# A change to a kernel

A Trainium2 kernel in Tile. Each change is traced through the code before it is run; then its result is given, and at the end why.

## The inputs

From the reference program:

~~~python
D_MODEL = 1024
BATCH = 1
SEQ = 512
DEPTH = 2
N_A_LAYERS = DEPTH // 2
N_B_LAYERS = DEPTH - N_A_LAYERS
N_DENSE_FFN = (DEPTH + 1) // 2
N_MOE_FFN = DEPTH // 2
S5_GROUP = 16
S5_GROUPS = D_MODEL // S5_GROUP
S5_STATE = 64
S5_DT_MIN = 1e-3
S5_DT_MAX = 1e-1
MLA_HEADS = 8
QK_NOPE = 128
QK_ROPE = 64
V_DIM = 128
Q_LORA = 256
KV_LORA = 128
ROPE_THETA = 10000.0
Q_BLOCK = 128
FFN_DIM = 2816
N_EXPERTS = 8
TOP_K = 2
EXPERT_DIM = 3584
ROUTE_BLOCK = 128
ALPHA = (2.0 * DEPTH) ** 0.25
BETA = (8.0 * DEPTH) ** -0.25
LN_EPS = 1e-5
RMS_EPS = 1e-6
kernel_name = 'yoco_s5_mla_moe_deepnorm'
~~~

The reference program's inputs, by name, type and shape:

~~~text
x: float32 [1, 512, 1024]
s5_lam_re: float32 [1, 64, 64]
s5_lam_im: float32 [1, 64, 64]
s5_log_step: float32 [1, 64]
s5_b_re: float32 [1, 64, 64, 16]
s5_b_im: float32 [1, 64, 64, 16]
s5_c_re: float32 [1, 64, 16, 64]
s5_c_im: float32 [1, 64, 16, 64]
s5_d: float32 [1, 1024]
s5_w_glu: float32 [1, 1024, 2048]
mla_q_w_a: float32 [1, 1024, 256]
mla_q_norm: float32 [1, 256]
mla_q_w_b: float32 [1, 256, 1536]
mla_o_w: float32 [1, 1024, 1024]
kv_w_a: float32 [1024, 192]
kv_norm: float32 [128]
kv_w_b: float32 [128, 2048]
ffn_w_in: float32 [1, 1024, 5632]
ffn_w_out: float32 [1, 2816, 1024]
moe_router: float32 [1, 1024, 8]
moe_w_in: float32 [1, 8, 1024, 7168]
moe_w_out: float32 [1, 8, 3584, 1024]
ln_g: float32 [2, 2, 1024]
ln_b: float32 [2, 2, 1024]
~~~

## The kernel

This version passes the check below. Parts that the changes do not touch are left out, as marked.

~~~python
import math
from contextlib import ExitStack
import concourse.bass as bass
import concourse.tile as tile
from concourse import mybir
F = mybir.dt.float32
R = mybir.dt.float32r
H = mybir.dt.float16
I32 = mybir.dt.int32
AF = mybir.ActivationFunctionType
OP = mybir.AluOpType
AX = mybir.AxisListType
D = 1024
KD = 8
SEQ = 512
TT = 4
G, NP, GC = 64, 64, 16
# ... lines 18 to 25 left out
NCH = ED // CH
# ... lines 27 to 44 left out
    def __getitem__(self, key):
        k = key[1]
        if isinstance(k, slice):
            return self.t[k.start // 4][(key[0], slice(k.start % 4, k.start % 4 + k.stop - k.start)) + key[2:]]
        return self.t[k // 4][(key[0], k % 4) + key[2:]]
class Stream:
    def __init__(self, k, chunks):
# ... lines 52 to 61 stand in the diff
            self.raw[i] = dst
            self.loaded += 1
    def convert(self, upto, alloc=None, eng=None, scale=None):
        nc = self.k.nc
        eng = eng or nc.vector
        while self.split < min(upto, len(self.chunks)):
            i = self.split
            self.load(i + 1)
            n = max(c[2] for c in self.chunks[i])
            raw = self.raw.pop(i)[:, :n]
            if alloc:
                hi, lo = (t[:, :n] for t in alloc())
            else:
                w = self.k.wp.tile([128, 2, 2048], R, name="wf", tag="wf", bufs=2)
                hi, lo = w[:, 0, :n], w[:, 1, :n]
            parts = len(scale) if scale else 1
            for j in range(parts):
                c = slice(j * n // parts, (j + 1) * n // parts)
                if scale:
                    nc.scalar.activation(hi[:, c], raw[:, c], AF.Copy, scale=scale[j])
                    nc.vector.scalar_tensor_tensor(lo[:, c], raw[:, c], scale[j], hi[:, c].bitcast(F), op0=OP.mult,
                                                   op1=OP.subtract)
                else:
                    nc.scalar.activation(hi[:, c], raw[:, c], AF.Copy)
                    eng.tensor_sub(lo[:, c], raw[:, c], hi[:, c].bitcast(F))
            self.out[i] = (hi, lo)
# ... lines 88 to 94 stand in the diff
        self.tc, self.nc, self.A, self.out = tc, tc.nc, A, out
        self.dev = dev or {}
        self.pools = []
    def pool(self, name, side, **kw):
        p = self.tc.alloc_tile_pool(name=name, bufs=1, side=side, **kw)
        self.pools.append(p)
        return p
# ... lines 102 to 105 left out
    def dump(self, name, ap):
        if name in self.dev.get("dump", {}):
            self.nc.sync.dma_start(self.dev["dump"][name], ap)
    def consts(self):
# ... lines 110 to 113 left out
        self.ident = p.tile([128, 128], F, name="ident")
        nc.vector.tensor_scalar(self.ident, jp, 0.0, None, op0=OP.is_equal)
        self.identr = p.tile([128, 128], R, name="identr")
        nc.vector.tensor_scalar(self.identr, jp, 0.0, None, op0=OP.is_equal)
# ... lines 118 to 121 left out
        self.before = p.tile([128, 128], H, name="before")
        nc.vector.tensor_scalar(self.before, jp, 0.0, None, op0=OP.is_gt)
# ... lines 124 to 128 left out
    def rsqrt(self, vs, mul, add):
# ... lines 130 to 136 left out
        for _ in range(3):
            if n == 1:
                for v, h, y, t in w:
                    V.scalar_tensor_tensor(t, y, y, h, op0=OP.mult, op1=OP.mult)
            else:
                for v, h, y, t in w:
                    V.tensor_mul(t, y, y)
                for v, h, y, t in w:
                    V.tensor_mul(t, t, h)
# ... lines 146 to 156 stand in the diff
        m = self.ln_sq(x, sums)
        yield
        self.ln_norm([m])
        yield
        self.ln_gb(x)
        yield
    def ln_sq(self, x, sums):
# ... lines 164 to 166 left out
        if sums.shape[1] == 2:
            V.tensor_scalar(nm, sums[:, 0:1], sums[:, 1:2], -1.0 / D, op0=OP.add, op1=OP.mult)
        else:
            V.tensor_reduce(nm, sums, axis=AX.X, op=OP.add)
            V.tensor_scalar(nm, nm, -1.0 / D, None, op0=OP.mult)
# ... lines 172 to 174 left out
    def ln_norm(self, ms):
        nc = self.nc
        rs = self.rsqrt([ss for _, _, ss in ms], 1.0 / D, 1e-5)
        nbs = [self.small([128, 1], "ln_nb") for _ in ms]
        for (x, nm, ss), r, nb in zip(ms, rs, nbs):
            nc.vector.tensor_mul(nb, nm, r)
        for (x, nm, ss), r, nb in zip(ms, rs, nbs):
            nc.scalar.activation(x, x, AF.Identity, scale=r, bias=nb)
    def ln_gb(self, x, cut=LNS):
        nc = self.nc
        g, b = self.gb[:, 0], self.gb[:, 1]
        for eng, c in ((nc.vector, slice(0, cut)), (nc.gpsimd, slice(cut, D))):
            eng.tensor_mul(x[:, c], x[:, c], g[:, c])
            eng.tensor_add(x[:, c], x[:, c], b[:, c])
    def bank(self, name="ps"):
        return self.ps.tile([128, 512], F, name=name, tag="ps", bufs=8)
    def transpose_tt(self, src, tt):
        nc = self.nc
        for hf in range(2):
            p = self.bank()
            for i in range(4):
                k = hf * 4 + i
                nc.tensor.transpose(p[:, i * 128:(i + 1) * 128], src[:, k * 128:(k + 1) * 128], self.ident)
            pv = p.rearrange("p (k t) -> p k t", k=4)
# ... lines 199 to 204 stand in the diff
        mm(out, lh, rl, start=False, stop=False, **kw)
        mm(out, ll, rh, start=False, stop=last, **kw)
    def glu_chunks(self):
        w = self.A["s5_w_glu"][0].rearrange("(k g r c) (v n) -> k r g c v n", k=4, r=2, c=GC, v=2)
        return [[(w[kp, r, :, :, v, q * 256:(q + 1) * 256], o + v * 256, o + (v + 1) * 256, None)
                 for kp in (k2, k2 + 1) for r in range(2) for v in range(2) for o in ((kp - k2) * 1024 + r * 512,)]
                for q in range(4) for k2 in (0, 2)]
    def glu_mms(self, acc, tt, kp, w):
        ts = slice(tt * 128, (tt + 1) * 128)
        for j in range(2):
            k = 2 * kp + j
            o = k % 4 * 512
            self.mm3(acc, self.xh[:, k, ts], self.xl[:, k, ts], w[0][:, o:o + 512], w[1][:, o:o + 512], k == 0, k == KD - 1)
    def glu_quarter(self, q, st, before=None):
# ... lines 219 to 225 stand in the diff
                self.glu_mms(acc[tt], tt, kp, w)
# ... lines 227 to 255 stand in the diff
        nc.scalar.activation(sg, acc[:, 256:], AF.Sigmoid)
        nc.vector.tensor_mul(sg, acc[:, :256], sg)
        x = self.X[:, tt, q * 256:(q + 1) * 256]
        nc.vector.scalar_tensor_tensor(x, x, ALPHA, sg, op0=OP.mult, op1=OP.add, accum_out=self.lsum[:, tt, q:q + 1])
    def ffn_chunks(self):
        w = self.A["ffn_w_in"][0].rearrange("(k p) (v f) -> p k v f", p=128, v=2)
        c = []
        for f in range(NF):
            c.append([(w[:, :, v, f * 128:(f + 1) * 128], v * 1024, (v + 1) * 1024,
                       lambda d: d.rearrange("p (k f) -> p k f", k=KD)) for v in range(2)])
        w = self.A["ffn_w_out"][0].rearrange("(f p) d -> p f d", p=128)
        for f in range(0, NF, 2):
            c.append([(w[:, f:f + 2], 0, 2048, lambda d: d.rearrange("p (f d) -> p f d", f=2))])
        return c
    def ffn_in(self, st, first):
# ... lines 271 to 276 stand in the diff
        for f in range(2, NF):
            self.ffn_f(f, st.get(self.c_ffn + f), 0, 512)
    def ffn_f(self, f, w, t0, t1):
        nc = self.nc
        wh, wl = w
        n = t1 - t0
        pg, pu = self.bank()[:, :n], self.bank()[:, :n]
        for v, p in enumerate((pg, pu)):
            for k in range(KD):
                c = slice(v * 1024 + k * 128, v * 1024 + (k + 1) * 128)
                self.mm3(p, wh[:, c], wl[:, c], self.xh[:, k, t0:t1], self.xl[:, k, t0:t1], k == 0, k == KD - 1)
# ... lines 288 to 290 left out
        if f // 2 not in self.h:
            h = self.slot("ffh", low=f // 2 >= 9).rearrange("p (a f t) -> p a f t", a=2, f=2)
            self.h[f // 2] = (h[:, 0], h[:, 1])
        hh, hl = (h[:, f % 2, t0:t1] for h in self.h[f // 2])
        nc.scalar.activation(hh, sg, AF.Copy)
        nc.vector.tensor_sub(hl, sg, hh.bitcast(F))
    def slot(self, name, dtype=R, low=False):
        shape = [128, 4096 if dtype == H else 2048]
# ... lines 299 to 304 stand in the diff
        for c in range(nchunk - 2):
            w = st.get(self.c_ffn + NF + c)
            h = self.h.pop(c)
            for tt in range(TT):
                self.out_mms(acc[tt], h, tt, w, c == 0, False)
        w = [st.get(self.c_ffn + NF + c, c == nchunk - 2) for c in (nchunk - 2, nchunk - 1)]
        hs = [self.h.pop(c) for c in (nchunk - 2, nchunk - 1)]
        for tt in range(TT):
            for i in range(2):
                self.out_mms(acc[tt], hs[i], tt, w[i], False, i == 1)
            yield acc[tt]
    def out_mms(self, acc, a, tt, w, first, last):
        ts = slice(tt * 128, (tt + 1) * 128)
        for k in range(2):
            for hf in range(2):
                s = slice(k * D + hf * 512, k * D + (hf + 1) * 512)
                self.mm3(acc[hf], a[0][:, k, ts], a[1][:, k, ts], w[0][:, s], w[1][:, s], first and k == 0, last and k == 1)
    def residual(self, tt, acc):
        sums = self.small([128, 2], "res_s")
        for hf in range(2):
            x = self.X[:, tt, hf * 512:(hf + 1) * 512]
            self.nc.vector.scalar_tensor_tensor(x, x, ALPHA, acc[hf], op0=OP.mult, op1=OP.add,
                                                accum_out=sums[:, hf:hf + 1])
        return self.ln(self.X[:, tt], sums)
    def mla_chunks(self):
# ... lines 330 to 332 left out
        for kk in range(2):
            c.append([(wk[:, 4 * kk:4 * kk + 4], 0, 768, lambda d: d.rearrange("p (k n) -> p k n", k=4)),
                      (wq[:, 4 * kk:4 * kk + 4], 768, 1792, lambda d: d.rearrange("p (k n) -> p k n", k=4))])
        wb = self.A["mla_q_w_b"][0].rearrange("(k p) (h n) -> p k h n", p=128, n=192)
        c.append([(wb[:, k, :, 128:192], k * 512, (k + 1) * 512, lambda d: d.rearrange("p (h n) -> p h n", n=64))
                  for k in range(2)])
        c.append([(wb[:, k, :, 0:128], k * 1024, (k + 1) * 1024, lambda d: d.rearrange("p (h n) -> p h n", n=128))
                  for k in range(2)])
        w = self.A["kv_w_b"].rearrange("p (h v n) -> p h v n", h=HEADS, v=2)
        for v in range(2):
            c.append([(w[:, :, v], 0, 1024, lambda d: d.rearrange("p (h n) -> p h n", h=HEADS))])
        w = self.A["mla_o_w"][0].rearrange("(f p) d -> p f d", p=128)
        for f in range(0, HEADS, 2):
            c.append([(w[:, f:f + 2], 0, 2048, lambda d: d.rearrange("p (f d) -> p f d", f=2))])
        return c
    def mla_setup(self):
# ... lines 349 to 354 left out
        nc.sync.dma_start(self.gq[:, 0:2], bass.AP(tensor=q.tensor, offset=q.offset, ap=[[1, 128], [128, 2]]))
        kvn = self.A["kv_norm"]
        nc.sync.dma_start(self.gq[:, 2:3], bass.AP(tensor=kvn.tensor, offset=kvn.offset, ap=[[1, 128], [1, 1]]))
        nc.gpsimd.tensor_scalar(self.gq[:, 0:2], self.gq[:, 0:2], 1.0 / math.sqrt(192.0), None, op0=OP.mult)
        view = lambda t: t.rearrange("p (k t) -> p k t", k=4)
        self.ch, self.cl = view(self.slot("ch")), view(self.slot("cl"))
        self.qa = [view(self.slot("qa")) for _ in range(2)]
        self.nt = self.slot("nt", F)
        self.rq = [self.slot("rq", F, low=True) for _ in range(2)]
    def mla_a(self, tt, wa):
        nc = self.nc
        p = self.bank()
        ts = slice(tt * 128, (tt + 1) * 128)
        for k in range(KD):
            for c0, c1, n, base in ((0, 192, 192, 0), (192, 448, 256, 768)):
                wh, wl = wa[k // 4]
                o = base + (k % 4) * n
                self.mm3(p[:, c0:c1], self.xh[:, k, ts], self.xl[:, k, ts], wh[:, o:o + n], wl[:, o:o + n],
# ... lines 373 to 377 left out
        nc.scalar.activation(self.junk[:, :128], p[:, :128], AF.Square, scale=128.0 ** -0.5, accum_out=ss[:, 0:1])
        nc.scalar.activation(self.junk[:, :256], p[:, 192:448], AF.Square, scale=1.0 / 16.0, accum_out=ss[:, 1:2])
        nc.scalar.activation(kr[:, 0], p[:, 128:192].rearrange("p (v n) -> p v n", v=2), AF.Copy)
# ... lines 381 to 385 left out
        cos = self.cs[:, tt, 0, None, :].to_broadcast([128, 2, 32])
        sw = bass.AP(tensor=k2.tensor, offset=k2.offset + 32, ap=[k2.ap[0], [-32, 2], [1, 32]])
# ... lines 388 to 393 left out
    def mla_a2(self, tt, n4):
        nc = self.nc
        ts = slice(tt * 128, (tt + 1) * 128)
        p = self.bank()
        for i in range(4):
            nc.tensor.transpose(p[:, i * 128:(i + 1) * 128], n4[:, i * 128:(i + 1) * 128], self.ident)
        pv = p.rearrange("p (k t) -> p k t", k=4)
        nc.scalar.activation(self.ch[:, :, ts], pv, AF.Copy)
        nc.vector.tensor_sub(self.cl[:, :, ts], pv, self.ch[:, :, ts].bitcast(F))
    def mla_rope_q(self, tt, w):
        nc = self.nc
        wh, wl = w
        ts = slice(tt * 128, (tt + 1) * 128)
        p = self.bank()
        for k in range(2):
            self.mm3(p, self.ch[:, k, ts], self.cl[:, k, ts], wh[:, k * 512:(k + 1) * 512],
                     wl[:, k * 512:(k + 1) * 512], k == 0, k == 1)
# ... lines 411 to 415 left out
        cos = self.cs[:, tt, 0, None, :].to_broadcast([128, 2, 32])[:, None].to_broadcast([128, HEADS, 2, 32])
        sin = self.cs[:, tt, 1:3][:, None].to_broadcast([128, HEADS, 2, 32])
        sw = bass.AP(tensor=p4.tensor, offset=p4.offset + 32, ap=[p4.ap[0], [64, HEADS], [-32, 2], [1, 32]])
# ... lines 419 to 422 left out
        nc.scalar.activation(qs[:, :, 0].bitcast(R), q3, AF.Copy)
        P.tensor_sub(qs[:, :, 1], q3, qs[:, :, 0])
    def mla_rope_t(self, tt):
        nc = self.nc
        ts = slice(tt * 128, (tt + 1) * 128)
        for hf in range(2):
            pt = self.bank()
            for i in range(4):
                o = 1024 + (hf * 4 + i) * 128
                nc.tensor.transpose(pt[:, i * 128:(i + 1) * 128], self.rq[tt % 2][:, o:o + 128], self.ident)
            nc.scalar.activation(self.qa[hf][:, :, ts], pt.rearrange("p (h t) -> p h t", h=4), AF.Copy)
    def mla_v(self, hg, dst, w):
        nc = self.nc
        vh, vl = (d.rearrange("p (t n) -> p t n", t=TT) for d in dst)
        hs = slice(hg * 512, hg * 512 + 512)
        for tt in range(TT):
            ts = slice(tt * 128, (tt + 1) * 128)
            p = self.bank()
            self.mm3(p, self.ch[:, 2, ts], self.cl[:, 2, ts], w[0][:, hs], w[1][:, hs], True, True)
            nc.scalar.activation(vh[:, tt], p, AF.Copy)
            nc.vector.tensor_sub(vl[:, tt], p, vh[:, tt].bitcast(F))
        self.v[hg] = (vh, vl)
    def mla_qk(self, h, wq, wk):
        nc = self.nc
        out = self.slot("qk").rearrange("p (a t) -> p a t", a=4)
        p = [self.bank() for _ in range(2)]
# ... lines 449 to 453 left out
        for i in range(2):
            nc.scalar.activation(out[:, 2 * i], p[i], AF.Copy)
            nc.vector.tensor_sub(out[:, 2 * i + 1], p[i], out[:, 2 * i].bitcast(F))
        return out
    def mla_scores(self, h, qb, qk):
# ... lines 459 to 461 left out
        p = self.bank()
        mm = nc.tensor.matmul
        qa = self.qa[h // 4][:, h % 4, qs]
        self.mm3(p[:, :n], qk[:, 0, qs], qk[:, 1, qs], qk[:, 2, :n], qk[:, 3, :n], True, False)
        mm(p[:, qs], self.identr, self.maskr, start=False, stop=False, skip_group_check=True)
        mm(p[:, :n], qa, self.ch[:, 3, :n], start=False, stop=False)
        mm(p[:, :n], qa, self.cl[:, 3, :n], start=False, stop=True)
        return p
    def mla_soft(self, qb, p):
# ... lines 471 to 473 left out
        nc.vector.tensor_reduce(nm, p[:, :n], axis=AX.X, op=OP.max, negate=True)
# ... lines 475 to 481 left out
        if qb == 3:
            nc.scalar.activation(e, e, AF.Copy, scale=r)
        elif qb == 2:
            nc.vector.tensor_scalar(e, e, r, None, op0=OP.mult)
        else:
            nc.gpsimd.tensor_mul(e, e, r.to_broadcast([128, n]))
        yield False
    def mla_pt(self, qb):
        nc = self.nc
        p = self.bank()
        for kb in range(qb + 1):
            ks = slice(kb * 128, (kb + 1) * 128)
            nc.tensor.transpose(p[:, ks], self.e[qb][:, ks], self.ident)
# ... lines 495 to 497 left out
        nc.scalar.activation(hi, pv, AF.Copy)
        return lambda: nc.vector.tensor_sub(lo, pv, hi.bitcast(F))
    def mla_pv(self, h):
        nc = self.nc
        vh, vl = self.v[h // 4]
        hs = slice((h % 4) * 128, (h % 4 + 1) * 128)
        ph, pl = (t.rearrange("p (k t) -> p k t", k=4) for t in self.pt)
        p = self.bank()
        mm = nc.tensor.matmul
        mm(p, vh[:, 0, hs], ph[:, 0], start=True, stop=False)
        for kb in range(1, 4):
            s = slice(kb * 128, 512)
            self.mm3(p[:, s], vh[:, kb, hs], vl[:, kb, hs], ph[:, kb, s], pl[:, kb, s], False, False,
                     skip_group_check=True)
        mm(p, vh[:, 0, hs], pl[:, 0], start=False, stop=False)
        mm(p, vl[:, 0, hs], ph[:, 0], start=False, stop=True)
        nc.scalar.activation(self.xh[:, h], p, AF.Copy)
        nc.vector.tensor_sub(self.xl[:, h], p, self.xh[:, h].bitcast(F))
    def mla(self, st):
        nc = self.nc
        c0 = self.c_mla
        X = self.X
        ln = []
        for tt, acc in enumerate(self.ffn_out(st)):
            ln.append(self.residual(tt, acc))
            next(ln[tt])
            if tt:
                next(ln[tt - 1])
            next(ln[tt])
            if tt in (0, 1):
                st.convert(c0 + 1 + tt, alloc=lambda: (self.slot("wah"), self.slot("wal")), eng=nc.gpsimd)
            if tt == 2:
                self.transpose_tt(X[:, 0], 0)
        self.tp.release()
        self.mla_setup()
        wa = [st.out.pop(c0 + i) for i in range(2)]
        self.transpose_tt(X[:, 1], 1)
        next(ln[3])
        self.load_gb(1, 0)
# ... lines 537 to 539 left out
        def a2(tt):
            self.mla_a2(tt, n4.pop(tt))
        a(0)
        self.transpose_tt(X[:, 2], 2)
        a(1)
        st.convert(c0 + 3, scale=[self.gq[:, k:k + 1] for k in range(2)])
        wr = st.out.pop(c0 + 2)
        a2(0)
        self.transpose_tt(X[:, 3], 3)
# ... lines 549 to 553 left out
        self.dump("x2", X)
        st.convert(c0 + 4, scale=[self.gq[:, k:k + 1] for k in range(2)])
        wq = st.out.pop(c0 + 3)
# ... lines 557 to 561 left out
        st.load(c0 + 6)
        def halves(low):
            t = self.slot("wkv", low=low)
            return t[:, :1024], t[:, 1024:]
        skv = [self.gq[:, 2:3]]
        st.convert(c0 + 5, alloc=lambda: halves(False), scale=skv)
        st.convert(c0 + 6, alloc=lambda: halves(False), scale=skv)
        wk, wv = st.out.pop(c0 + 4), st.out.pop(c0 + 5)
# ... lines 570 to 572 left out
        del wr
# ... lines 574 to 577 left out
        self.mla_v(0, [self.big.tile([128, 2048], R, name="v0", tag="r8", bufs=6) for _ in range(2)], wv)
        self.mla_v(1, [self.slot("v1") for _ in range(2)], wv)
        del wv
        self.mla_rope_t(3)
        self.rq = None
        self.pt = [self.slot("pt", low=True) for _ in range(2)]
        ep = self.pool("softmax", "left")
        self.e = [ep.tile([128, (qb + 1) * 128], F, name=f"e{qb}") for qb in range(TT)]
        st.load(c0 + 8)
        soft = []
        for h in range(HEADS + 1):
            if h == HEADS:
                wq = wk = qk = self.qa = self.ch = self.cl = None
            for qb in range(TT):
                if h:
                    low = self.mla_pt(qb)
                soft = [m for m in soft if next(m)]
                if h:
                    low()
                if h < HEADS:
                    soft.append(self.mla_soft(qb, self.mla_scores(h, qb, qk)))
                    next(soft[-1])
# ... lines 600 to 621 left out
        for tt in range(TT):
# ... lines 623 to 630 left out
            ln = self.residual(tt, acc)
# ... lines 632 to 721 left out
        for tt in range(TT):
# ... lines 723 to 751 left out
        for tt in range(TT):
# ... lines 753 to 808 left out
        for tt in range(TT):
# ... lines 810 to 857 left out
    def moe_conv(self, i, part):
# ... lines 859 to 861 left out
        raw = self.mraw.pop((i, part))
# ... lines 863 to 869 left out
        nc.scalar.activation(hi, raw, AF.Copy, scale=WS)
        self.mlo.append((3 * i + part, lo, raw, hi))
    def moe_lo(self):
        if self.mlo:
            n, lo, raw, hi = self.mlo.pop(0)
# ... lines 875 to 888 left out
        sg = self.hp.tile([128, max(CAPS)], F, name="hs", tag="hs", bufs=3)[:, :cap]
# ... lines 890 to 897 left out
    def moe_out(self, i):
# ... lines 899 to 906 left out
        for ft in range(2):
            hh, hl = self.mh.pop((i, ft))
            first, last = c == 0 and ft == 0, c == NCH - 1 and ft == 1
# ... lines 910 to 955 left out
        for tt in range(TT):
# ... lines 957 to 963 left out
        for tt in range(TT):
# ... lines 965 to 972 left out
        for _ in range(2):
# ... lines 974 to 976 left out
    def moe(self, late):
# ... lines 978 to 995 left out
        at = [0] * len(PLAN)
        rows = []
# ... lines 998 to 1073 left out
        for tt in range(TT):
# ... lines 1075 to 1084 left out
    def general(self, flag):
# ... lines 1086 to 1089 left out
        with tc.If(reg > 0):
# ... lines 1091 to 1100 left out
            for e in range(NE):
                wi = self.A["moe_w_in"][0, e].rearrange("(k p) (v f) -> p k v f", p=128, v=2)
                wo = self.A["moe_w_out"][0, e].rearrange("(f p) d -> p f d", p=128)
                with tc.For_i(0, ED // 128, 1) as f:
# ... lines 1105 to 1108 left out
                    nc.sync.dma_start(w2, wo[:, bass.ds(f, 1)].rearrange("p o d -> p (o d)"))
                    b = [ps.tile([128, 512], F, name="gp", tag="gp", bufs=6) for _ in range(2)]
# ... lines 1111 to 1123 left out
            for tt in range(TT):
                sums = self.small([128, 1], "fin_s")
                V.tensor_reduce(sums, acc[:, tt], axis=AX.X, op=OP.add)
                list(self.ln(acc[:, tt], sums))
# ... lines 1128 to 1130 left out
    def s5_loads(self):
        nc = self.nc
        A = self.A
        p = self.r2
        self.b = p.tile([128, 2, 32, GC], F, name="b")
        self.prm_in = p.tile([96, 128], F, name="prm_in")
        self.ls = p.tile([96, 2], F, name="ls")
        pair = lambda a: a[0].rearrange("(g r) p -> g (r p)", r=2)
        nc.sync.dma_start(self.ls[64:96], A["s5_log_step"][0].rearrange("(g r) -> g r", r=2))
        nc.scalar.dma_start(self.prm_in[0:32], pair(A["s5_lam_re"]))
        nc.sync.dma_start(self.prm_in[32:64], pair(A["s5_lam_im"]))
# ... lines 1142 to 1145 left out
        self.bz = self.big.tile([128, 2 * 16 * 64 + GC], F, name="s5_bz", tag="r8", bufs=6)
        nc.gpsimd.memset(self.bz, 0.0)
        self.cin = self.big.tile([128, 2048], F, name="cin", tag="r8", bufs=6).rearrange(
            "q (i k r p) -> q i k r p", i=2, k=8, r=2)
        for i, n in enumerate(("s5_c_re", "s5_c_im")):
            src = A[n][0].rearrange("g c p -> (g c) p").rearrange("(k q) p -> q k p", q=128)
            for r in range(2):
                nc.sync.dma_start(self.cin[:, i, :, r], src)
        x = A["x"][0].rearrange("(j t) d -> j t d", t=L)
        self.xj = []
        for q in range(2):
# ... lines 1157 to 1159 left out
            self.xj.append(t)
    def s5_tile(self, name, shape=(128, 32), dtype=F):
        return self.r2.tile(list(shape), dtype, name="s5_" + name)
    def s5_params(self):
        nc = self.nc
        V = nc.vector
        T = self.s5_tile
        MAGIC = 12582912.0
        V.tensor_copy(self.prm_in[64:96].rearrange("p (r s) -> p r s", r=2),
                      self.ls[64:96, :, None].to_broadcast([32, 2, 64]))
        ps = self.bank()
        nc.tensor.transpose(ps[:, :96], self.prm_in, self.ident[:96, :96])
        prm = T("prm", (128, 3, 32))
        V.tensor_copy(prm, ps[:, :96].rearrange("p (a g) -> p a g", a=3))
        lr, li, ls = prm[:, 0], prm[:, 1], prm[:, 2]
        def expm1(x, nm):
            c, n, r, q, s, e = (T(nm + str(i)) for i in range(6))
# ... lines 1177 to 1190 left out
        th = T("th")
        V.tensor_mul(th, li, dt)
        k = T("k")
# ... lines 1194 to 1198 left out
        w = self.w = T("w", (128, 4, 32))
        sh = T("sh")
        nc.scalar.activation(w[:, 2], th, AF.Sin)
        nc.scalar.activation(sh, th, AF.Sin, scale=0.5)
        a = T("a")
        V.tensor_mul(a, lr, dt)
        em1, mag = expm1(a, "em")
        cm1 = T("cm1")
# ... lines 1207 to 1209 left out
        P = self.pw = self.r1.tile([128, 3, 4, 32], F, name="s5_pw")
        m1 = T("m1")
# ... lines 1212 to 1215 left out
        t = T("t", (128, 2, 32))
        den = T("den", (128, 2, 32))
# ... lines 1218 to 1220 left out
        f = T("f", (128, 4, 32))
# ... lines 1222 to 1231 left out
        for i in range(3):
# ... lines 1233 to 1238 left out
            V.tensor_scalar(P[:, i, 1::2], P[:, i, 2, None, :].to_broadcast([128, 2, 32]), -1.0, None, op0=OP.mult)
        self.bb = self.r3.tile([128, 2, 32, GC], F, name="s5_bb")
        self.cmul(V, self.bb, self.b, f, 0, 32)
    def s5_phases(self, mag):
# ... lines 1243 to 1246 left out
        for i in range(9):
# ... lines 1248 to 1254 left out
            if i == 3:
# ... lines 1256 to 1258 left out
                P.tensor_mul(c[:, 3, 0:3:2], c[:, 3, 0:3:2], t[:, 0, None, :].to_broadcast([128, 2, 32]))
# ... lines 1260 to 1266 left out
    def s5_decay(self):
        self.dec = self.big.tile([128, 32, NJ], F, name="dec", tag="r8", bufs=6)
        self.nc.scalar.activation(self.dec, self.m8[:, :, None].to_broadcast([128, 32, NJ]), AF.Copy)
        self.nc.vector.memset(self.dec[:, :, 0:1], 0.0)
    def s5_e(self, eng, h):
        E = self.big.tile([128, 2, 16, NJ], F, name="s5_E", tag="r8", bufs=6)
        eng.memset(E[:, 0, :, 0:1], 1.0)
        eng.memset(E[:, 1, :, 0:1], 0.0)
        for i in range(6):
            n = 1 << i
            self.cmul(eng, E[:, :, :, n:2 * n], E[:, :, :, 0:n], self.wp2[:, 3 + i, :, h * 16:h * 16 + 16], 0, 16)
        return E
    def cmul(self, eng, dst, x, cf, g0, g1, conj=False):
# ... lines 1280 to 1283 left out
        nm = "s5_ctv" if eng is self.nc.vector else "s5_ctp"
        for g in range(g0, g1, step):
# ... lines 1286 to 1290 left out
            eng.tensor_mul(t, self.swap(xs), ci[:, :, s, None].to_broadcast(sh))
            eng.tensor_mul(dst[:, :, s], xs, cr[:, :, s].to_broadcast(sh))
            eng.tensor_add(dst[:, :, s], dst[:, :, s], t)
    @staticmethod
    def swap(x):
        return bass.AP(tensor=x.tensor, offset=x.offset + x.ap[1][0], ap=[x.ap[0], [-x.ap[1][0], 2]] + list(x.ap[2:]))
    def s5_u(self):
        nc = self.nc
        xg = self.big.tile([128, 2048], F, name="s5_xg", tag="r8", bufs=6)[:NJ]
        xg = xg.rearrange("j (v g t c) -> j v g t c", v=2, t=L, c=GC)
        def copy(b):
            nc.scalar.activation(xg[:, b % 2], self.xj[b // 4][:, :, b % 4 * 128:(b % 4 + 1) * 128].rearrange(
                "j t (g c) -> j g t c", c=GC), AF.Copy)
# ... lines 1304 to 1307 left out
        for b in range(8):
# ... lines 1309 to 1311 left out
            p = self.bank()
            for i in range(8):
                nc.tensor.transpose(p[:, i * 64:(i + 1) * 64], x[:, i].rearrange("j t c -> j (t c)"), self.ident[:64, :64])
            nc.scalar.activation(self.U[:, b * 8:(b + 1) * 8], p.rearrange("p (g j) -> p g j", g=8), AF.Copy)
    def s5_a(self, eng, h):
        A = self.wp.tile([128, 2, 16, L * GC], F, name="s5_A", tag="wf", bufs=2)
        at = lambda t0, t1: A[:, :, :, t0 * GC:t1 * GC]
        hs = slice(h * 16, h * 16 + 16)
        pw = lambda i: self.pw[:, i, :, hs]
        self.cmul(eng, at(7, 8), self.bb[:, :, hs], pw(0), 0, 16)
        self.cmul(eng, at(6, 7), at(7, 8), pw(0), 0, 16)
        self.cmul(eng, at(4, 6), at(6, 8), pw(1), 0, 16)
        self.cmul(eng, at(0, 4), at(4, 8), pw(2), 0, 16)
        return A
    def s5_in(self, h, A, E):
# ... lines 1327 to 1330 left out
        def trans(b, hh):
            p = self.bank()
            at = self.r3.tile([128, 2, 2, 128], F, name="s5_at", tag="s5_at", bufs=2)
            for i in range(2):
                for part in range(2):
                    o = (2 * i + part) * 128
                    nc.tensor.transpose(p[:, o:o + 128], A[:, part, b * 4 + hh * 2 + i], self.ident)
            nc.scalar.activation(at.rearrange("p i a s -> p (i a s)"), p, AF.Copy)
            return at
        nxt = trans(0, 0)
        for b in range(4):
            q = self.bank()
            for hh in range(2):
# ... lines 1344 to 1346 left out
                for i in range(2):
                    g = (h * 16 + b * 4 + hh * 2 + i) * 2
                    for part in range(2):
                        o = ((hh * 2 + i) * 2 + part) * 64
                        for par in range(2):
                            rows = slice(par * 64, par * 64 + 64)
                            nc.tensor.matmul(q[rows, o:o + 64], at[:, i, part, rows], self.U[:, g + par],
# ... lines 1354 to 1357 left out
    def turn(self, dst, x, E, back):
# ... lines 1359 to 1362 left out
        V.tensor_mul(t, self.swap(x), E[:, 1, None].to_broadcast(sh))
        V.tensor_mul(dst, x, E[:, 0, None].to_broadcast(sh))
        for part in range(2):
            op = V.tensor_add if back == (part == 0) else V.tensor_sub
            op(dst[:, part], dst[:, part], t[:, part])
    def s5_scan(self, h, E):
        V = self.nc.vector
        hs = slice(h * 16, h * 16 + 16)
        dec = self.dec[:, hs].rearrange("p g j -> p (g j)")
        for part in range(2):
            s = self.S[:, part, hs].rearrange("p g j -> p (g j)")
# ... lines 1374 to 1377 left out
    def s5_c(self):
        nc = self.nc
        for part in range(2):
            for hf in range(2):
                p = self.bank()
                for k in range(4):
                    nc.tensor.transpose(p[:, k * 128:(k + 1) * 128],
                                        self.cin[:, part, hf * 4 + k].rearrange("q r p -> q (r p)"), self.ident)
                pv = p.rearrange("p (k g r c) -> p (k g) r c", k=4, g=4, r=2)
                for par in range(2):
                    rows = slice(par * 64, par * 64 + 64)
                    nc.scalar.activation(self.O[rows, part, hf * 16:hf * 16 + 16, 0:GC], pv[rows, :, par], AF.Copy,
                                         scale=-1.0 if part else 1.0)
    def s5_o(self, eng, h):
        hs = slice(h * 16, h * 16 + 16)
        ot = lambda l0, l1: self.O[:, :, hs, l0 * GC:l1 * GC]
        for i, n in enumerate((1, 2, 4)):
            self.cmul(eng, ot(n, 2 * n), ot(0, n), self.pw[:, i, :, hs], 0, 16, conj=True)
    def s5_dd(self):
        V = self.nc.vector
        p = self.r2
        eye = p.tile([128, 2 * GC], F, name="s5_eye")
        V.tensor_reduce(eye, self.ident.rearrange("p (q c) -> p c q", q=4), axis=AX.X, op=OP.add)
        dr = p.tile([8, 2, 4, 2, GC], F, name="s5_dr")
        d4 = self.d8.rearrange("k (v q c) -> k v q c", v=2, c=GC)
        ps = self.bank()
        for v in range(2):
            V.tensor_copy(dr[:, v], d4[:, v, :, None].to_broadcast([8, 4, 2, GC]))
            self.nc.tensor.transpose(ps[:, v * 8:v * 8 + 8], dr[:, v].rearrange("k q s c -> k (q s c)"), self.ident[:8, :8])
        self.dd = self.r3.tile([128, 2, 8, 2 * GC], F, name="s5_dd")
# ... lines 1408 to 1423 stand in the diff
            for k in range(4):
                c = slice(k * 128, (k + 1) * 128)
                o = [b[w * 64:w * 64 + 64, c] for w in range(2)]
                prs = [k * 4 + v * 2 + w for w in range(2)]
                O = [self.O[:, :, h * 16 + pr] for pr in prs]
                own, late = ([[self.bz[:, part * 1024 + pr * 64 + sh:part * 1024 + pr * 64 + sh + 64]
                               for part in range(2)] for pr in prs] for sh in (GC, 0))
                for w in range(2):
                    mm(o[w], own[w][0], O[w][:, 0], start=True, stop=False, tile_position=(0, w * 64))
                mm(b[:, k * 128:k * 128 + 2 * GC], self.ident, self.dd[:, v, h * 4 + k], start=False, stop=False,
                   skip_group_check=True)
                for part in range(2):
                    for w in range(2):
                        mm(o[w][:, GC:], late[w][part], O[w][:, part, :128 - GC], start=False, stop=False,
                           tile_position=(0, w * 64), skip_group_check=True)
                for w in range(2):
                    mm(o[w], own[w][1], O[w][:, 1], start=False, stop=True, tile_position=(0, w * 64))
# ... lines 1441 to 1449 stand in the diff
        y = self.r1.tile([128, L, 2, 4, GC], F, name="s5_y", tag="s5_y", bufs=2)
        T = self.T[dp // 2]
        halves = [slice(par * 64, par * 64 + 64) for par in range(2)]
        for i in range(2):
            dt = 2 * dp + i
            p = self.bank()
            for q in range(4):
                pr = dt * 4 + q
                c = slice(q * 128, (q + 1) * 128)
                for par, rows in enumerate(halves):
                    mm(p[rows, c], self.U[:, 2 * pr + par], T[:, (q % 2 * 2 + par) * 8 + q // 2 * 4 + dt % 4], start=True, stop=False,
                       tile_position=(0, par * 64))
                for part in range(2):
                    for par, rows in enumerate(halves):
                        mm(p[rows, c], self.S[rows, part, pr, 0:NJ], self.O[rows, part, pr], start=False,
                           stop=part == 1, tile_position=(par * 64, par * 64))
# ... lines 1466 to 1468 left out
    def s5_xt(self, h):
        for x, n in ((self.xh, "xh"), (self.xl, "xl")):
            x.t[h] = self.big.tile([128, 4, 512], R, name=n, tag="r8", bufs=6)
    def s5_act(self, dp):
        nc = self.nc
        y = self.ydt.pop(dp)
        for t0 in (0, 4):
            p = self.bank()
            for t in range(4):
                nc.tensor.transpose(p[:, t * 128:(t + 1) * 128], y[:, t0 + t].rearrange("j i q c -> j (i q c)"), self.ident)
            pv = p.rearrange("p (t r j) -> p r t j", t=4, r=2)
            hi, lo = (x[:, 2 * dp:2 * dp + 2].rearrange("p r (j t) -> p r t j", t=L)[:, :, t0:t0 + 4]
                      for x in (self.xh, self.xl))
            nc.scalar.activation(hi, pv, AF.Copy)
            nc.vector.tensor_sub(lo, pv, hi.bitcast(F))
    def run(self):
        nc, tc = self.nc, self.tc
        phases = self.dev.get("phases", "all")
        self.consts()
        dram = self.pool("scratch", None, space=bass.MemoryType.DRAM)
        self.Y = dram.tile([SLOTS, D], F, name="Y")
        psA = self.ps = self.pool("psA", None, space=bass.MemoryType.PSUM)
        self.wp = self.pool("w", "right")
        self.big = self.pool("big", "left")
        if phases != "moe":
            V = nc.vector
            self.r1 = self.pool("s5_1", "right")
            self.U = self.r1.tile([128, G, NJ], F, name="s5_U")
            self.S = self.r1.tile([128, 2, 32, NJ], F, name="s5_S")
            self.O = self.r1.tile([128, 2, 32, L * GC], F, name="s5_O")
            self.r3 = self.pool("s5_3", "right")
            self.r2 = self.pool("s5_2", "right")
            self.T, self.ydt = {}, {}
            self.s5_loads()
            self.s5_dd()
            self.s5_params()
            self.s5_c()
            self.cin = None
            self.s5_u()
# ... lines 1508 to 1513 stand in the diff
            self.s5_decay()
# ... lines 1515 to 1539 stand in the diff
            self.X = self.pool("x", "left").tile([128, TT, D], F, name="X")
            nc.sync.dma_start(self.X, self.A["x"][0].rearrange("(t p) d -> p t d", p=128))
            self.gbp = self.pool("gb", "left")
            self.tp = self.pool("glu_t", "left")
            self.lsum = self.small([128, TT, 4], "lsum", bufs=1)
            def before(kp):
# ... lines 1546 to 1562 stand in the diff
            self.mla(st)
            del st
            self.x3t = None
            self.sp.release()
        else:
            self.X = self.pool("x", "left").tile([128, TT, D], F, name="X")
            self.gbp = self.pool("gb", "left")
# ... lines 1570 to 1572 left out
            nc.gpsimd.dma_start(self.X, self.A["x3"].rearrange("(t p) d -> p t d", p=128))
# ... lines 1574 to 1585 left out
        self.load_gb(1, 1)
# ... lines 1587 to 1591 left out
        self.pg = self.pool("psG", None, space=bass.MemoryType.PSUM)
        self.py = self.pool("psY", None, space=bass.MemoryType.PSUM)
# ... lines 1594 to 1634 left out
~~~

## The check

Each version is built for the chip and then run in the instruction-level simulator with its race detector on. The run must end, and the outputs must be finite and agree with the reference within bounds. A version can fail by a data race, a semaphore race, a deadlock, NaN or inf, wrong values, a read of memory that it has not written, or a refusal by the build. The simulator fills memory that was never written with NaN and refuses most reads of bytes that still belong to an earlier tile. Tile gives a tile its slot at its first write; tiles of one tag take their slots in the order in which the code first writes them, while other ready work may be reordered; a deadlock over slots is found when the kernel is built.

## Change 1, to the kernel above

~~~diff
--- before.py
+++ after.py
@@ -52,10 +52,10 @@
         self.k, self.chunks = k, chunks
         self.raw, self.out = {}, {}
         self.loaded = self.split = 0
-    def load(self, upto):
+    def load(self, upto, alloc=None):
         while self.loaded < min(upto, len(self.chunks)):
             i = self.loaded
-            dst = self.k.big.tile([128, 2048], F, name="raw", tag="r8", bufs=6)
+            dst = alloc() if alloc else self.k.big.tile([128, 2048], F, name="raw", tag="r8", bufs=6)
             for ap, lo, hi, view in self.chunks[i]:
                 d = dst[:, lo:hi]
                 self.k.nc.sync.dma_start(view(d) if view else d, ap)
@@ -88,7 +88,7 @@
             self.split += 1
     def get(self, i, ahead=True):
         self.convert(i + (2 if ahead else 1))
-        self.load(i + 4)
+        self.load(i + (4 if ahead else 3))
         return self.out.pop(i)
 class Kernel:
     def __init__(self, tc, A, out, dev=None):
@@ -146,11 +146,11 @@
             for v, h, y, t in w:
                 V.scalar_tensor_tensor(y, t, 1.5, y, op0=OP.add, op1=OP.mult)
         return [y for v, h, y, t in w]
-    def load_gb(self, layer, which):
+    def load_gb(self, layer, which, eng=None):
         g = self.gbp.tile([128, 2, D], F, name="gb", tag="gb", bufs=1)
         for i, n in enumerate(("ln_g", "ln_b")):
             src = self.A[n][layer, which]
-            self.nc.gpsimd.dma_start(g[:, i], bass.AP(tensor=src.tensor, offset=src.offset, ap=[[0, 128], [1, D]]))
+            (eng or self.nc.gpsimd).dma_start(g[:, i], bass.AP(tensor=src.tensor, offset=src.offset, ap=[[0, 128], [1, D]]))
         self.gb = g
         self.junk = self.gbp.tile([128, D], mybir.dt.bfloat16, name="junk", tag="junk", bufs=1)
     def ln(self, x, sums):
@@ -199,6 +199,10 @@
             hi = self.xh[:, hf * 4:hf * 4 + 4, tt * 128:(tt + 1) * 128]
             nc.scalar.activation(hi, pv, AF.Copy)
             nc.vector.tensor_sub(self.xl[:, hf * 4:hf * 4 + 4, tt * 128:(tt + 1) * 128], pv, hi.bitcast(F))
+    def warm(self, n):
+        p = self.bank("warm").rearrange("p (a b) -> p a b", a=4)
+        for _ in range(n):
+            self.nc.tensor.matmul(p, self.identr, self.identr[:, None].to_broadcast([128, 4, 128]), start=True, stop=True)
     def mm3(self, out, lh, ll, rh, rl, first, last, **kw):
         mm = self.nc.tensor.matmul
         mm(out, lh, rh, start=first, stop=False, **kw)
@@ -219,7 +223,7 @@
         acc = [self.bank("glu") for _ in range(TT)]
         for kp in range(4):
             if kp % 2 == 0:
-                w = st.get(2 * q + kp // 2)
+                w = st.get(2 * q + kp // 2, not before)
             if before:
                 before(kp)
             for tt in range(TT):
@@ -227,29 +231,30 @@
                 if kp == 3:
                     self.glu_evac(q, tt, acc[tt])
     def glu_last(self, st):
-        ws = [st.get(6), st.get(7, False)]
+        ws = [st.out.pop(i) for i in (6, 7)]
         ln = []
         for tt in range(TT):
             acc = self.bank("glu")
+            if tt == 0:
+                st.convert(self.c_ffn + 2, alloc=self.pair)
+                st.load(self.c_ffn + 4)
             for kp in range(4):
                 self.glu_mms(acc, tt, kp, ws[kp // 2])
-            if tt == TT - 1:
-                del ws
+            if tt in (1, 2):
+                next(ln[tt - 1])
+            if tt >= 2:
+                self.transpose_tt(self.X[:, tt - 2], tt - 2)
+            if tt == 3:
+                next(ln[2])
             self.glu_evac(3, tt, acc)
             ln.append(self.ln(self.X[:, tt], self.lsum[:, tt]))
             next(ln[tt])
-            if tt:
-                next(ln[tt - 1])
-            if tt < TT - 1:
+            if tt < 2:
                 next(ln[tt])
-            if tt == 2:
-                self.transpose_tt(self.X[:, 0], 0)
-        first = [st.get(self.c_ffn, False)]
+        next(ln[2])
         next(ln[3])
-        self.transpose_tt(self.X[:, 1], 1)
         next(ln[3])
-        first.append(st.get(self.c_ffn + 1, False))
-        return first
+        return [st.out.pop(self.c_ffn + i) for i in range(2)]
     def glu_evac(self, q, tt, acc):
         nc = self.nc
         sg = self.tp.tile([128, 256], F, name="glu_s", tag="glu_s", bufs=2)
@@ -271,6 +276,7 @@
         for f in range(2):
             self.ffn_f(f, first[f], 0, 256)
             self.transpose_tt(self.X[:, 2 + f], 2 + f)
+            st.convert(self.c_ffn + 3 + f)
         for f in range(2):
             self.ffn_f(f, first[f], 256, 512)
         first.clear()
@@ -299,6 +305,8 @@
         if low:
             return self.sl.tile(shape, dtype, name=name, tag="s8", bufs=2)
         return self.sp.tile(shape, dtype, name=name, tag="s8", bufs=9)
+    def pair(self):
+        return self.slot("wh"), self.slot("wl")
     def ffn_out(self, st):
         nchunk = NF // 2
         acc = [[self.bank() for _ in range(2)] for _ in range(TT)]
@@ -1408,16 +1416,19 @@
         sh = [128, 2, 8, 2 * GC]
         dq = ps[:, :16].rearrange("p (v k) -> p v k", v=2)
         V.tensor_tensor(self.dd, dq[:, :, :, None].to_broadcast(sh), eye[:, None, None, :].to_broadcast(sh), op=OP.mult)
-    def s5_k(self, h):
-        nc = self.nc
-        mm = nc.tensor.matmul
+    def s5_bz(self, h):
         hs = slice(h * 16, h * 16 + 16)
-        T = self.r1.tile([128, 32, 128], F, name="s5_T", tag="s5_T", bufs=1)
-        nc.scalar.activation(T, self.ident[:, None, :].to_broadcast([128, 32, 128]), AF.Copy, scale=0.0)
         for par in range(2):
             rows = slice(par * 64, par * 64 + 64)
-            nc.scalar.activation(self.bz[rows, GC:].rearrange("p (a g s c) -> p a g s c", a=2, s=4, c=GC)[:, :, :, 2 * par],
-                                 self.bb[rows, :, hs], AF.Copy)
+            self.nc.scalar.activation(self.bz[rows, GC:].rearrange("p (a g s c) -> p a g s c", a=2, s=4, c=GC)[:, :, :, 2 * par],
+                                      self.bb[rows, :, hs], AF.Copy)
+    def s5_t(self, h):
+        self.T[h] = self.r1.tile([128, 32, 128], F, name="s5_T", tag="s5_T", bufs=1)
+        return self.T[h]
+    def s5_k(self, h):
+        nc = self.nc
+        mm = nc.tensor.matmul
+        T = self.T[h]
         K = self.big.tile([128, 2, 4, 128], F, name="s5_K", tag="r8", bufs=6)
         for v in range(2):
             b = self.bank()
@@ -1441,9 +1452,8 @@
             nc.scalar.activation(K[:, v], b.rearrange("p (k n) -> p k n", k=4), AF.Copy)
         for t in range(0, 128, 32):
             for w in range(4):
-                nc.sync.dma_start(T[t:t + 32, w * 8:w * 8 + 8, t:],
+                (nc.gpsimd if h and w == 3 else nc.sync).dma_start(T[t:t + 32, w * 8:w * 8 + 8, t:],
                                   K[w * 32:w * 32 + 32, :, :, :128 - t].rearrange("p a b n -> p (a b) n"))
-        self.T[h] = T
     def s5_y(self, dp):
         nc = self.nc
         mm = nc.tensor.matmul
@@ -1508,6 +1518,9 @@
             E = [self.s5_e(nc.gpsimd, h) for h in range(2)]
             self.s5_o(V, 0)
             A0 = self.s5_a(V, 0)
+            nc.scalar.activation(self.s5_t(0), self.ident[:, None, :].to_broadcast([128, 32, 128]), AF.Copy, scale=0.0)
+            self.s5_bz(0)
+            self.warm(14)
             self.s5_k(0)
             self.s5_in(0, A0, E[0])
             del A0
@@ -1515,25 +1528,29 @@
             self.s5_scan(0, E[0])
             E[0] = None
             A1 = self.s5_a(nc.gpsimd, 1)
+            self.s5_bz(1)
             self.r2.release()
             self.c_ffn = 8
             self.c_mla = 8 + NF + NF // 2
             st = Stream(self, self.glu_chunks() + self.ffn_chunks() + self.mla_chunks())
             st.load(1)
+            st.convert(1, eng=nc.gpsimd)
+            self.warm(24)
             self.s5_y(0)
             self.s5_o(V, 1)
             self.s5_y(1)
             self.T.clear()
+            nc.gpsimd.memset(self.s5_t(1), 0.0)
             self.xh, self.xl = Halves(None, None), Halves(None, None)
             self.s5_xt(0)
             self.s5_act(0)
+            self.s5_act(1)
             self.s5_in(1, A1, E[1])
             del A1
+            self.s5_k(1)
+            self.bz = None
             self.s5_scan(1, E[1])
             E = self.dec = None
-            self.s5_act(1)
-            self.s5_k(1)
-            self.bz = None
             st.load(2)
             self.r3.release()
             self.s5_xt(1)
@@ -1546,17 +1563,24 @@
                 if kp == 2:
                     self.s5_y(2)
                     self.s5_y(3)
-                if kp >= 2:
-                    self.s5_act(kp)
+                    self.s5_act(2)
+                    self.s5_act(3)
+                if kp == 3:
+                    st.convert(3)
             self.glu_quarter(0, st, before)
             self.T = None
             self.r1.release()
-            self.load_gb(0, 0)
+            self.load_gb(0, 0, nc.sync)
             self.sl = self.pool("s8_low", "right")
             self.sp = self.pool("s8", "right")
             self.h = {}
-            for q in range(1, 3):
-                self.glu_quarter(q, st)
+            self.glu_quarter(1, st)
+            def ahead(kp):
+                if kp == 2:
+                    st.load(10, lambda: self.slot("raw", F))
+                    st.convert(8, alloc=self.pair)
+            self.glu_quarter(2, st, ahead)
+            st.convert(9, alloc=self.pair)
             self.ffn_in(st, self.glu_last(st))
             self.dump("x1", self.X)
             self.load_gb(0, 1)
~~~

### Trace

1. Hunks in order.
 - `load` gains `alloc`; raw tiles may come from a tag other than `r8`.
 - `get` loads to `i + 3` when `ahead` is false.
 - `load_gb` gains `eng`.
 - `warm` is new: one `ps` bank, n matmuls of `identr`.
 - `glu_quarter` passes `not before` as `ahead`.
 - `glu_last` pops chunks 6 and 7, converts through `pair`, and reorders the `ln` steps and transposes.
 - `ffn_in` adds `st.convert(self.c_ffn + 3 + f)` (tag `wf`).
 - `pair` is new: two `s8` slots.
 - `s5_k` splits into `s5_bz`, `s5_t` and `s5_k`; some T copies move to gpsimd.
 - `run` reorders the S5 tail, converts chunk 0 early, clears T[1] on gpsimd, loads `gb` on sync, and prefetches chunks 8 and 9 into `s8`.

2. `warm`. The output is a [128, 4, 128] fp32 view: 512 columns, exactly one 2 KiB bank. Both operands are `identr`, dtype R, in SBUF, written in `consts`. The moving operand repeats it with step 0, a legal read. Each matmul has `start=True, stop=True`, so no group stays open, and TensorE writes land in issue order. Nobody reads the bank, so no stale value escapes. It is one tile of eight, and its release needs only those matmuls. Closed.

3. T and bz. `s5_t(0)` is written in full by `AF.Copy, scale=0.0` over finite `ident` before the copies of `s5_k(0)`. `s5_t(1)` follows `self.T.clear()` and takes the only `s5_T` slot once the matmuls of `s5_y(0)` and `s5_y(1)` end. Those do not need T[1], so there is no cycle. The memset covers all 32*128 elements; the copies write `T[t:t+32, ..., t:]` afterwards, disjoint from one another. `s5_y(2)` reads `self.T[1]` after `s5_k(1)`. The gpsimd copy is F to F, SBUF to SBUF, with no transpose.
 Does `s5_bz(1)` overwrite what `s5_k(0)` still reads? It writes the same columns of the tile `bz`, later in the code, so the tracked write-after-read holds it. It reads `self.bb`, a tile of `r3`; only `r2` is released just after. `s5_k(1)` reads `self.dd` of `r3` before `self.r3.release()`. Closed.

4. Order of the S5 tail. `s5_k(1)` reads O for h = 1, written by `s5_o(V, 1)` earlier, and touches neither S nor E. `s5_act(1)` writes `xh[:, 2:4]`, in t[0], allocated by `s5_xt(0)`; its y comes from `s5_y(1)`, already traced. `s5_y(2)` reads S for h = 1 after `s5_scan(1, E[1])`. Both y slots are free by then.

5. Tag `r8`, six slots. At `s5_k(1)` the live tiles are bz, E[1], dec, xh0, xl0 and the new K: six. Chunk 0's raw would be a seventh. It is consumed by `st.convert(1, eng=nc.gpsimd)`, whose reads are the scalar copy and the gpsimd subtract; neither waits on K. K0 ended with its copies, and E[0] is dropped. So exactly six fit.
 Could scratch in `turn` or `s5_scan` be on `r8`? Their lines are left out, but before the change bz, E[1], dec, raw0, xh0 and xl0 were all live at `s5_in(1)`, already six, so a further tile there would have blocked the passing version.
 After that bz, E and dec go. Raw1 and raw2 join xh0 and xl0; `get(1, False)` converts chunk 1 and loads raw3; then `s5_act(2)` first writes xh1 and xl1: xh0, xl0, raw2, raw3, xh1, xl1, six. `before(3)` converts chunk 2. In quarter 1, `get(2)` converts 3 and loads 4 and 5; `get(3)` converts 4 and loads 6. In quarter 2, `get(4, False)` does nothing new; `get(5, False)` converts 5 and loads 7. Four halves and two raws each time, and convert precedes load. Closed.

6. Tag `wf`, two slots. From A0 on, the order of first writes is A0, A1, chunks 0, 1, 2, 3, 4, 5, 10, 11. Chunk 0 waits for A0, last read in `s5_in(0)`. Chunk 1 waits for A1, read in `s5_in(1)`, coded earlier. Chunk 2 (`before(3)`) waits for chunk 0, whose matmuls are those of kp 0 and 1, all coded earlier. Chunk 4 waits for 2, and 5 for 3, likewise. Chunk 10 takes 4's slot and 11 takes 5's, both finished before `glu_last`. In `ffn_in`, f = 2 calls `get(10)`, already converted; f = 3 converts 12 over 10, whose readers are coded earlier. No tile waits on a later user.

7. Tag `s8`, nine slots. In `ahead(2)`, `loaded` is 8 and `split` is 6, so `load(10, ...)` makes raw8 and raw9, and `convert(8)` makes four tiles for chunks 6 and 7: six slots. `st.convert(9)` adds two: eight. In `glu_last`, chunk 9's wh takes the ninth. Its wl needs a slot: raw8 was consumed by chunk 8's conversion, which already has both its outputs. h[0] then takes raw9's slot, freed by chunk 9's conversion. h[1] to h[4] take the four tiles of chunks 6 and 7 after `glu_last`; h[5] to h[8] take chunks 8 and 9 after `first.clear()`. h[9] and h[10] use `low`. It fits. The pool is created before quarter 1. Slots are 2048 four-byte elements, so the F raw and R outputs match, and no pool grows.

8. Indices. `ws` pops 6 and 7, converted in `ahead`. The returned list pops 8 and 9, converted by limits 9 and 10. `convert(11)` and `convert(12)` in `ffn_in` make chunks 10 and 11. Every popped key exists.

9. `glu_last` sequence. Each `ln` has three yields: square, norm, gain. ln[0]: two at tt 0, third at tt 1. ln[1]: two at tt 1, third at tt 2. ln[2]: first at tt 2, norm at tt 3, gain after the loop. ln[3]: one in the loop, two after. So X[:, 0] is complete before its transpose at tt 2, and X[:, 1] before tt 3; tokens 2 and 3 are complete before `ffn_in`.
 Does the transpose overwrite `xh` that GLU still needs? It writes columns of tokens 0 or 1; the remaining products use tokens 2 and 3, and the earlier ones precede it. Closed.

10. PSUM in quarter 0: four accumulators stay live while `s5_y` and `s5_act` rotate through the other four banks, and their evacuations do not depend on the accumulators. kp 2 and 3 read xh halves 4 to 7 after `s5_act(2)` and `s5_act(3)`.

11. `get` with the shorter load. At the end of `ffn_out`, the c_mla + 2 raw is no longer prefetched; `convert` has `self.load(i + 1)`, so it is loaded before use. Later left-out calls gain no extra live tile from a later load. `load_gb` on sync is a plain broadcast load without cast; the Trainium skill gives plain loads to sync and lets a DMA source repeat elements.

12. Weighing: no fault was found. The riskiest new access is K of `s5_k(1)`, needing the sixth `r8` slot while E[1] and dec live; it closes on `st.convert(1, eng=nc.gpsimd)`, which frees raw0. Next is chunk 9's wl in `s8`, closed by raw8's consumption. The remaining doubt lies in left-out lines. The forecast is a pass.

Verdict before the run: it passes the check (chance of passing: 82 in 100).

### Result

The version passed the check.

## Why change 1 passed

A near version deadlocked:

~~~text
DeadlockException: Deadlock detected!
Tile xl_1223 (needed by I-1430, InstTensorTensor from kernel.py::1485) is waiting for a slot of tag 'r8' of pool 'big' (bufs=6); all of that tag's slots are held by raw_1240, raw_1249, raw_1309, xh_1222, xh_922, xl_923.
If the tiles on a line above must be live at the same time, raise bufs= for their tag or give some of them another tag.
  line 1640, in kernel: with tile.TileContext(nc) as tc:
~~~

From that version to this one (the hunks that bear on the fault; 9 others are left out):

~~~diff
--- before.py
+++ after.py
@@ -89,5 +89,5 @@
     def get(self, i, ahead=True):
         self.convert(i + (2 if ahead else 1))
-        self.load(i + 4)
+        self.load(i + (4 if ahead else 3))
         return self.out.pop(i)
 class Kernel:
~~~

The tight place is tag `r8` in quarter 0, where `s5_act(2)` first writes the second `xh` and `xl` tiles. Six slots exist. `st.load(2)` leaves raw 1. `get(0, False)` loads up to 3, adding raw 2. `get(1, False)` converts chunk 1, freeing raw 1, and loads up to 4, adding raw 3. Raw 2 and 3 plus four halves make six. The line that keeps this is `self.load(i + (4 if ahead else 3))`.

The near version's `self.load(i + 4)` brings raw 2 and 3 at the first call and raw 4 at the second. With `xh_922`, `xl_923` and `xh_1222` that is six, and `xl_1223` is the seventh. This matches the message: three raws hold slots. The raws are likely chunks 2, 3 and 4, as their ids all follow `xl_1223`, while raw 1 was created before `s5_xt(1)`.

`st.convert(3)`, which would free raw 2, stands after `s5_act(2)`. Why no such conversion ran ahead in the near version is not shown. In the earlier passing kernel `get(1)` also converted chunk 2, so two raws remained.

The rule, from the message: tiles live together must fit `bufs=6`; the loads and conversions in the code give the count. The near version gives no program, so nothing reaches a chip.

The trace in hindsight. Step 5 decided it: "raw2, raw3, xh1, xl1, six" is the very count that the near version exceeds by one. Recounts agree: tag `s8` reaches nine slots in step 7, with the last `wl` taking raw 8's slot; the `wf` order of step 6 and the yields of step 9 hold too. Step 12 ranked K of `s5_k(1)` as riskiest, while the near run broke at `xl`, a place step 5 had counted.

Steps 5 and 11 rested partly on left-out lines (scratch in `turn` and `s5_scan`, later `convert` and `load` calls). The pass settles those for the build and the simulator.

To carry over. When a prefetching call converts one chunk fewer but still loads as far ahead, recount the tag's live tiles at the next first write of a long-lived tile in that tag, and check that the conversion freeing a slot is coded before it.
